# A change to a kernel

A Trainium2 kernel in Tile. Each change is traced through the code before it is run; then its result is given, and at the end why.

## The reference

~~~python
import jax, jax.numpy as jnp
from jax import lax
import numpy as np
D_MODEL = 1024
BATCH = 1
SEQ = 512
DEPTH = 1
CHUNK = 64
D_RNN = 1280
RNN_HEADS = 20
RNN_HEAD_DIM = D_RNN // RNN_HEADS
CONV_WIDTH = 4
LRU_C = 8.0
D_SGU = 1024
SGU_GROUPS = 8
SGU_GROUP_DIM = D_SGU // SGU_GROUPS
SGU_BLOCK = 128
N_BRANCH = 2
D_FF = 4 * D_MODEL
D_IN = 2 * D_RNN + 2 * D_SGU + N_BRANCH * D_MODEL
EPS = 1e-6
kernel_name = "hybrid_rglru_sgu_gated_encoder"
def rmsnorm(x, g):
    xf = x.astype(jnp.float32)
    y = xf * lax.rsqrt(jnp.mean(xf * xf, axis=-1, keepdims=True) + EPS)
    return (y * g.astype(jnp.float32)).astype(x.dtype)
def layernorm(x, g, b):
    xf = x.astype(jnp.float32)
    mu = jnp.mean(xf, axis=-1, keepdims=True)
    xc = xf - mu
    y = xc * lax.rsqrt(jnp.mean(xc * xc, axis=-1, keepdims=True) + EPS)
    return (y * g.astype(jnp.float32) + b.astype(jnp.float32)).astype(x.dtype)
def causal_depthwise_conv(x, w, b):
    s = x.shape[1]
    xp = jnp.pad(x, ((0, 0), (CONV_WIDTH - 1, 0), (0, 0)))
    y = b
    for k in range(CONV_WIDTH):
        y = y + xp[:, k:k + s, :] * w[k]
    return y
def rg_lru(x, w_a, b_a, w_x, b_x, lam):
    bsz, s, _ = x.shape
    xh = x.reshape(bsz, s, RNN_HEADS, RNN_HEAD_DIM)
    r = jax.nn.sigmoid(jnp.einsum('bshi,hij->bshj', xh, w_a) + b_a).reshape(bsz, s, D_RNN)
    i = jax.nn.sigmoid(jnp.einsum('bshi,hij->bshj', xh, w_x) + b_x).reshape(bsz, s, D_RNN)
    log_a = (-LRU_C * r.astype(jnp.float32)) * jax.nn.softplus(-lam.astype(jnp.float32))
    a = jnp.exp(log_a)
    norm = jnp.sqrt(-jnp.expm1(2.0 * log_a))
    u = norm * (i * x).astype(jnp.float32)
    def combine(left, right):
        a_l, b_l = left
        a_r, b_r = right
        return a_l * a_r, a_r * b_l + b_r
    _, h = lax.associative_scan(combine, (a, u), axis=1)
    return h.astype(x.dtype)
def spatial_gating(u, v, w_s, b_s, ln_g, ln_b):
    bsz, s, _ = u.shape
    nblk = s // SGU_BLOCK
    v = layernorm(v, ln_g, ln_b)
    vb = v.reshape(bsz, nblk, SGU_BLOCK, SGU_GROUPS, SGU_GROUP_DIM)
    chunk_id = jnp.arange(SGU_BLOCK) // CHUNK
    mask = (chunk_id[:, None] >= chunk_id[None, :]).astype(w_s.dtype)
    mixed = jnp.einsum('gts,bnsgc->bntgc', w_s * mask, vb)
    mixed = mixed + jnp.transpose(b_s)[None, None, :, :, None]
    return u * mixed.reshape(bsz, s, D_SGU)
def hybrid_layer(x, norm_mix_g, w_in, conv_w, conv_b, lru_w_a, lru_b_a, lru_w_x, lru_b_x,
                 lru_lambda, sgu_ln_g, sgu_ln_b, sgu_w_s, sgu_b_s, w_branch_a, w_branch_b,
                 w_out, norm_ffn_g, w_up, w_down):
    h = rmsnorm(x, norm_mix_g)
    proj = jnp.einsum('bsd,de->bse', h, w_in)
    cuts = np.cumsum([D_RNN, D_RNN, D_SGU, D_SGU, D_MODEL])
    x_rnn, g_rnn, u, v, gate_a, gate_b = jnp.split(proj, cuts, axis=-1)
    xr = causal_depthwise_conv(x_rnn, conv_w, conv_b)
    ya = rg_lru(xr, lru_w_a, lru_b_a, lru_w_x, lru_b_x, lru_lambda) * jax.nn.gelu(g_rnn)
    ya = jnp.einsum('bsr,rd->bsd', ya, w_branch_a)
    yb = spatial_gating(jax.nn.gelu(u), jax.nn.gelu(v), sgu_w_s, sgu_b_s, sgu_ln_g, sgu_ln_b)
    yb = jnp.einsum('bsc,cd->bsd', yb, w_branch_b)
    merged = jax.nn.sigmoid(gate_a) * ya + jax.nn.sigmoid(gate_b) * yb
    x = x + jnp.einsum('bsd,de->bse', merged, w_out)
    h2 = rmsnorm(x, norm_ffn_g)
    f = jnp.square(jax.nn.relu(jnp.einsum('bsd,df->bsf', h2, w_up)))
    return x + jnp.einsum('bsf,fd->bsd', f, w_down)
def setup_inputs(seed: int = 0) -> dict:
    key = jax.random.key(seed)
    ks = jax.random.split(key, 24)
    f32 = jnp.float32
    def nrm(k, shape, scale):
        return jax.random.normal(k, shape, f32) * scale
    a_c = jax.random.uniform(ks[7], (DEPTH, D_RNN), f32, 0.9, 0.999)
    a0 = a_c ** (1.0 / LRU_C)
    lru_lambda = jnp.log(a0) - jnp.log1p(-a0)
    return {
        "x": nrm(ks[0], (BATCH, SEQ, D_MODEL), 1.0),
        "norm_mix_g": 1.0 + nrm(ks[1], (DEPTH, D_MODEL), 0.02),
        "w_in": nrm(ks[2], (DEPTH, D_MODEL, D_IN), D_MODEL ** -0.5),
        "conv_w": nrm(ks[3], (DEPTH, CONV_WIDTH, D_RNN), CONV_WIDTH ** -0.5),
        "conv_b": nrm(ks[4], (DEPTH, D_RNN), 0.02),
        "lru_w_a": nrm(ks[5], (DEPTH, RNN_HEADS, RNN_HEAD_DIM, RNN_HEAD_DIM), RNN_HEAD_DIM ** -0.5),
        "lru_b_a": nrm(ks[6], (DEPTH, RNN_HEADS, RNN_HEAD_DIM), 0.02),
        "lru_w_x": nrm(ks[8], (DEPTH, RNN_HEADS, RNN_HEAD_DIM, RNN_HEAD_DIM), RNN_HEAD_DIM ** -0.5),
        "lru_b_x": nrm(ks[9], (DEPTH, RNN_HEADS, RNN_HEAD_DIM), 0.02),
        "lru_lambda": lru_lambda,
        "sgu_ln_g": 1.0 + nrm(ks[10], (DEPTH, D_SGU), 0.02),
        "sgu_ln_b": nrm(ks[11], (DEPTH, D_SGU), 0.02),
        "sgu_w_s": nrm(ks[12], (DEPTH, SGU_GROUPS, SGU_BLOCK, SGU_BLOCK), SGU_BLOCK ** -0.5),
        "sgu_b_s": 1.0 + nrm(ks[13], (DEPTH, SGU_GROUPS, SGU_BLOCK), 0.02),
        "w_branch_a": nrm(ks[14], (DEPTH, D_RNN, D_MODEL), D_RNN ** -0.5),
        "w_branch_b": nrm(ks[15], (DEPTH, D_SGU, D_MODEL), D_SGU ** -0.5),
        "w_out": nrm(ks[16], (DEPTH, D_MODEL, D_MODEL), D_MODEL ** -0.5),
        "norm_ffn_g": 1.0 + nrm(ks[17], (DEPTH, D_MODEL), 0.02),
        "w_up": nrm(ks[18], (DEPTH, D_MODEL, D_FF), D_MODEL ** -0.5),
        "w_down": nrm(ks[19], (DEPTH, D_FF, D_MODEL), D_FF ** -0.5),
        "final_norm_g": 1.0 + nrm(ks[20], (D_MODEL,), 0.02),
    }
def reference(x, norm_mix_g, w_in, conv_w, conv_b, lru_w_a, lru_b_a, lru_w_x, lru_b_x,
              lru_lambda, sgu_ln_g, sgu_ln_b, sgu_w_s, sgu_b_s, w_branch_a, w_branch_b,
              w_out, norm_ffn_g, w_up, w_down, final_norm_g):
    for l in range(DEPTH):
        x = hybrid_layer(x, norm_mix_g[l], w_in[l], conv_w[l], conv_b[l], lru_w_a[l], lru_b_a[l],
                         lru_w_x[l], lru_b_x[l], lru_lambda[l], sgu_ln_g[l], sgu_ln_b[l],
                         sgu_w_s[l], sgu_b_s[l], w_branch_a[l], w_branch_b[l], w_out[l],
                         norm_ffn_g[l], w_up[l], w_down[l])
    return rmsnorm(x, final_norm_g)
_first_inputs = setup_inputs
def setup_inputs(seed=0):
    import zlib
    import numpy as np
    out = dict(_first_inputs(seed))
    spreads = {}
    factors = {'norm_mix_g': 3.885,
     'lru_b_a': 60.502,
     'lru_b_x': 51.103,
     'sgu_ln_g': 36.175,
     'sgu_ln_b': 33.39,
     'sgu_b_s': 29.128,
     'norm_ffn_g': 14.147,
     'final_norm_g': 8.813,
     'conv_b': 7.129}
    for name, (base, spread) in spreads.items():
        noise = np.random.default_rng([zlib.crc32(name.encode()), seed]).standard_normal(out[name].shape)
        drawn = base * np.exp(spread * noise) if base else spread * noise
        out[name] = __import__('jax').numpy.asarray(drawn.astype(out[name].dtype))
    for name, factor in factors.items():
        out[name] = (out[name] * factor).astype(out[name].dtype)
    return out
_narrow_inputs = setup_inputs
def setup_inputs(seed=0):
    out = dict(_narrow_inputs(seed))
    wider = {'conv_b': 3.97,
     'lru_b_a': 4.02,
     'lru_b_x': 4.13,
     'sgu_ln_g': 4.03,
     'sgu_ln_b': 4.03,
     'sgu_b_s': 4.01,
     'final_norm_g': 3.35}
    for name, times in wider.items():
        mean = out[name].mean()
        out[name] = (mean + times * (out[name] - mean)).astype(out[name].dtype)
    return out
_drawn_inputs = setup_inputs
def setup_inputs(seed=0):
    import zlib
    import numpy as np
    out = dict(_drawn_inputs(seed))
    spreads = {}
    factors = {}
    for name, (base, spread) in spreads.items():
        noise = np.random.default_rng([zlib.crc32(name.encode()), seed]).standard_normal(out[name].shape)
        drawn = base * np.exp(spread * noise) if base else spread * noise
        out[name] = __import__('jax').numpy.asarray(drawn.astype(out[name].dtype))
    for name, factor in factors.items():
        out[name] = (out[name] * factor).astype(out[name].dtype)
    return out
~~~

## The kernel

This version passes the check below. Parts that the changes do not touch are left out, as marked.

~~~python
from contextlib import ExitStack
import numpy as np
import concourse.bass as bass
import concourse.tile as tile
from concourse import mybir
from concourse.masks import make_identity
from concourse._compat import with_exitstack
F32 = mybir.dt.float32
F32R = mybir.dt.float32r
AF = mybir.ActivationFunctionType
ALU = mybir.AluOpType
P = 128
T = 512
D = 1024
KT = D // P
R = 1280
RT = R // P
NB = T // P
G = 8
FF = 4096
NCH = 4
FT = FF // NCH // P
# ... lines 23 to 28 stand in the diff
)
ORDER = [(s[:-1], int(s[-1])) for s in ORDER.split()]
C_GMIX = 0
C_GFFN = C_GMIX + KT
C_CW = C_GFFN + KT
C_CB = C_CW + 4 * RT
C_BA = C_CB + RT
C_BX = C_BA + RT
C_LAM = C_BX + RT
C_BS = C_LAM + RT
NPAR = C_BS + G
PRODUCTS = ("p1", "p2", "p5", "p6", "p3", "p7", "p4")
HK = KT // 2
HT = T // 2
# ... lines 43 to 70 stand in the diff
    pad = padp.tile([P, 424], F32, name="pad")
    nc.gpsimd.memset(pad[:, 0:8], 0.0)
    x_stack, t_stack = ExitStack(), ExitStack()
    xp = x_stack.enter_context(tc.tile_pool(name="xp", bufs=24, side="right", reuse_waits="tile"))
    tp = t_stack.enter_context(tc.tile_pool(name="tp", bufs=51, reuse_waits="tile"))
    def t2(name, dt=F32, shape=None):
        return tp.tile(shape or [P, T], dt, tag="t2", name=name)
    def tx(name, dt=F32):
        return xp.tile([P, T], dt, tag="tx", name=name)
    def psum(name):
        return ps.tile([P, T], F32, tag="ps", name=name)
    par_sb = const.tile([P, NPAR], F32, name="par_sb")
    def pc(i):
        return par_sb[:, i : i + 1]
    nc.scalar.dma_start(out=par_sb, in_=par)
    ones = const.tile([P, P], F32, name="ones")
    nc.vector.memset(ones, 1.0 / D)
    warm = psum("warm")
    for _ in range(WARM):
        nc.tensor.matmul(warm[:, 0:P], ones, ones, start=True, stop=True)
    eps_t = const.tile([P, 1], F32, name="eps_t")
    nc.vector.memset(eps_t, EPS)
    first_table = const.tile([P, 1], F32, name="first_table")
    nc.scalar.activation(first_table, eps_t, AF.Sqrt)
    def split(src, hi, lo, scale=None):
        if scale is None:
            nc.scalar.activation(hi, src, AF.Copy)
            nc.vector.tensor_tensor(out=lo, in0=src, in1=hi.bitcast(F32), op=ALU.subtract)
        else:
            nc.scalar.activation(hi, src, AF.Copy, scale=scale)
            nc.vector.scalar_tensor_tensor(
                out=lo, in0=src, scalar=scale, in1=hi.bitcast(F32), op0=ALU.mult, op1=ALU.subtract
            )
    def parts(name, src, scale=None, shape=None, new=None):
        if new is None:
            hi, lo = t2(f"{name}h", F32R, shape), t2(f"{name}l", F32R, shape)
        else:
            hi, lo = new(f"{name}h", F32R), new(f"{name}l", F32R)
        split(src, hi, lo, scale)
        return hi, lo
    now = [0]
    due = {}
    mp = [None]
    def later(n, fn):
        due.setdefault(now[0] + n, []).append(fn)
    def tick():
# ... lines 117 to 173 stand in the diff
            nc.gpsimd.dma_start(out=lo, in_=src, accum_op=ALU.add)
        else:
            w = UB * P // pieces
            for i in range(pieces):
                sl = slice(i * w, (i + 1) * w)
                split(src[:, sl], hi[:, sl], lo[:, sl])
        ready[n] = (hi, lo)
    prep = [None]
    def ahead_of(n, whole):
        if prep[0] is not None:
            prep[0](n, whole)
    def item():
        n = pos[0]
# ... lines 187 to 199 stand in the diff
    def blocks(n=1):
        if block[0] == UB:
            block[:] = [0, item()]
        sl = slice(block[0] * P, (block[0] + n) * P)
        block[0] += n
        return block[1][0][:, sl], block[1][1][:, sl]
    def mm3(acc, lhs, rhs, start, stop):
        nc.tensor.matmul(acc, lhs[0], rhs[0], start=start, stop=False)
        nc.tensor.matmul(acc, lhs[0], rhs[1], start=False, stop=False)
        nc.tensor.matmul(acc, lhs[1], rhs[0], start=False, stop=stop)
    def col_tile(name, mov):
        acc = psum(name)
# ... lines 212 to 215 left out
    xts = [t2(f"xt{k}") for k in range(KT)]
    def load_x(k):
        nc.sync.dma_start(out=xts[k], in_=xT[k])
# ... lines 219 to 226 left out
    for k in range(5, KT):
        load_x(k)
    xg = [None] * KT
    ssq = t2("ssq")
# ... lines 231 to 242 left out
    r_tok = const.tile([P, NB], F32, name="r_tok")
# ... lines 244 to 251 left out
        nc.tensor.matmul(ms_b, ones, ssq, start=True, stop=True)
# ... lines 253 to 255 left out
        nc.scalar.activation(r_b, ms_b, AF.Sqrt, bias=eps_t)
# ... lines 257 to 259 left out
        acc = [psum(f"{name}{h}_{b}") for b in range(NB)]
# ... lines 261 to 273 left out
    def first(k):
# ... lines 275 to 287 left out
    rstd = const.tile([P, NB], F32, name="rstd")
# ... lines 289 to 292 left out
    def v_stats():
        for b in range(NB):
            nc.vector.bn_aggr(out=mv[:, b, :], in_=stats[:, b, :, :].rearrange("p a c -> p (a c)"))
        nc.scalar.activation(rstd, mv[:, :, 1], AF.Sqrt, bias=eps_t)
        nc.vector.reciprocal(rstd, rstd)
    def u_out(h, acc):
        for b in range(NB):
            nc.scalar.activation(u_t[b][h], acc[b], AF.Gelu_apprx_tanh, scale=r_tok[:, b : b + 1])
# ... lines 301 to 303 left out
    ident = const.tile([P, P], F32, name="ident")
    def side_loads():
        for i in range(2):
            for h in range(2):
                t = ln_sb[i][h] = t2(f"ln{i}_{h}")
                nc.scalar.dma_start(out=t, in_=ln[i : i + 1, h * T : (h + 1) * T].partition_broadcast(P))
        make_identity(nc, ident)
    def ws_in(i):
        raw = t2(f"wsr{i}")
        nc.scalar.dma_start(out=raw, in_=wsT[:, i * T : (i + 1) * T])
        nc.gpsimd.memset(raw.rearrange("p (g t) -> p g t", t=P)[64:128, :, 0:64], 0.0)
        later(1, lambda: ws.append(parts(f"ws{i}", raw)))
    def lw_in(i):
        raw = t2(f"lwr{i}")
        nc.scalar.dma_start(out=raw, in_=lruw[:, i * T : (i + 1) * T])
        later(1, lambda: lw.append(parts(f"lw{i}", raw)))
    def lru_block(j, n):
        s = (j % 2) * 2 + n
        return tuple(a[:, s * P : (s + 1) * P] for a in lw[j // 2])
    sp = const.tile([P, RT], F32, name="sp")
    ea = const.tile([P, RT], F32, name="ea")
    q = const.tile([P, RT], F32, name="q")
    q2 = const.tile([P, RT], F32, name="q2")
# ... lines 327 to 333 stand in the diff
        nc.vector.tensor_scalar(out=q, in0=ea, scalar1=2.0, scalar2=None, op0=ALU.add)
        nc.vector.reciprocal(q, q)
        nc.vector.tensor_tensor(out=q, in0=q, in1=ea, op=ALU.mult)
        nc.vector.tensor_tensor(out=q2, in0=q, in1=q, op=ALU.mult)
        nc.vector.memset(sp, 1.0 / 17.0)
        for n in range(15, 0, -2):
            nc.vector.tensor_tensor(out=sp, in0=sp, in1=q2, op=ALU.mult)
            nc.vector.tensor_scalar(out=sp, in0=sp, scalar1=1.0 / n, scalar2=None, op0=ALU.add)
        nc.vector.tensor_tensor(out=sp, in0=sp, in1=q, op=ALU.mult)
        nc.vector.tensor_scalar(out=q, in0=lam, scalar1=-1.0, scalar2=0.0, op0=ALU.mult, op1=ALU.max)
        nc.vector.scalar_tensor_tensor(out=sp, in0=sp, scalar=2.0, in1=q, op0=ALU.mult, op1=ALU.add)
        nc.vector.tensor_scalar(out=cneg, in0=sp, scalar1=-8.0, scalar2=None, op0=ALU.mult)
        nc.vector.tensor_scalar(out=cpos, in0=sp, scalar1=8.0, scalar2=None, op0=ALU.mult)
    vn = {}
    def norm_v(g):
        h, c0 = divmod(g * P, T)
        t = t2(f"vn{g}", F32, [P, NB, P])
        for b in range(NB):
            nc.vector.tensor_scalar(
                out=t[:, b, :], in0=v_t[b][h][:, c0 : c0 + P], scalar1=mv[:, b, 0:1], scalar2=rstd[:, b : b + 1],
                op0=ALU.subtract, op1=ALU.mult,
            )
        gl, bl = (ln_sb[i][h][:, c0 : c0 + P].unsqueeze(1).broadcast_to([P, NB, P]) for i in range(2))
        nc.vector.tensor_tensor(out=t, in0=t, in1=gl, op=ALU.mult)
        nc.vector.tensor_tensor(out=t, in0=t, in1=bl, op=ALU.add)
        vn[g] = parts(f"vn{g}", t, None, [P, NB, P])
    yb = [None] * G
    def mix(g):
        h, c0 = divmod(g * P, T)
        wg = tuple(a[:, (g % 4) * P : (g % 4 + 1) * P] for a in ws[g // 4])
        acc = psum(f"mix{g}")
        mm3(acc, wg, vn.pop(g), True, True)
        ybt = t2(f"ybt{g}", F32, [P, NB, P])
        for b in range(NB):
            nc.vector.scalar_tensor_tensor(
                out=ybt[:, b, :], in0=acc[:, b * P : (b + 1) * P], scalar=pc(C_BS + g),
                in1=u_t[b][h][:, c0 : c0 + P], op0=ALU.add, op1=ALU.mult,
            )
        def turn():
            tr = psum(f"ybT{g}")
            for b in range(NB):
# ... lines 375 to 380 stand in the diff
    later(2, decay)
    later(3, lambda: ws_in(0))
    acc = tok_half("v", 1)
    v_out(1, acc)
    v_stats()
    for g in range(G):
        later(1 + g - g // 4, lambda g=g: norm_v(g))
    later(1, lambda: ws_in(1))
    later(5, lambda: lw_in(0))
    acc = tok_half("u", 0)
    u_out(0, acc)
    acc = tok_half("u", 1)
    u_out(1, acc)
    for g in range(G):
        later(1 + g, lambda g=g: mix(g))
    h_t, ya = [None] * RT, [None] * RT
    def x_out(j, acc):
        xrp = tp.tile([P, T + 4], F32, tag="xrp", name=f"xrp{j}", bufs=2)
        nc.gpsimd.memset(xrp[:, 0:4], 0.0)
        nc.vector.tensor_tensor(out=xrp[:, 4:], in0=acc, in1=r_b, op=ALU.mult)
        xr = t2(f"xr{j}")
        nc.vector.tensor_scalar(
            out=xr, in0=xrp[:, 1 : 1 + T], scalar1=pc(C_CW + j), scalar2=pc(C_CB + j), op0=ALU.mult, op1=ALU.add
        )
        for k in range(1, 4):
            nc.vector.scalar_tensor_tensor(
                out=xr, in0=xrp[:, 1 + k : 1 + k + T], scalar=pc(C_CW + k * RT + j), in1=xr, op0=ALU.mult, op1=ALU.add
            )
        ya_, yb_ = t2(f"xra{j}", F32R), t2(f"xrb{j}", F32R)
        lo_h, hi_h = slice(0, 64), slice(64, P)
        nc.scalar.activation(ya_[lo_h], xr[lo_h], AF.Copy)
# ... lines 412 to 414 left out
        xs = (ya_, yb_)
# ... lines 416 to 419 left out
        acc = [psum(f"gate{j}_{n}") for n in range(2)]
# ... lines 421 to 426 left out
        for dst, n, src, o, c in (
            (rg, 0, lo_h, lo_h, C_BA), (rg, 1, hi_h, hi_h, C_BA), (ig, 0, hi_h, lo_h, C_BX), (ig, 1, lo_h, hi_h, C_BX)
        ):
            nc.scalar.activation(dst[o], acc[n][src], AF.Sigmoid, bias=par_sb[o, c + j : c + j + 1])
        a, s, w = t2(f"a{j}"), t2(f"s{j}"), t2(f"w{j}")
        nc.scalar.activation(a, rg, AF.Exp, scale=cneg[:, j : j + 1])
        nc.scalar.activation(s, rg, AF.Tanh, scale=cpos[:, j : j + 1])
# ... lines 434 to 444 left out
    def g_out(j, acc):
# ... lines 446 to 448 left out
        def prod():
            nc.vector.tensor_tensor(out=gr, in0=gr, in1=h_t[j], op=ALU.mult)
            ya[j] = parts(f"ya{j}", gr)
        later(5, prod)
    sig = {}
    mg = [None] * KT
    def gate_out(kind, j, acc):
        gs = sig[kind, j] = t2(f"{kind}s{j}")
        nc.vector.tensor_tensor(out=gs, in0=acc, in1=r_b, op=ALU.mult)
        nc.scalar.activation(gs, gs, AF.Sigmoid)
    def branch_b_out(j, acc):
        gs = sig["gb", j]
        nc.vector.tensor_tensor(out=gs, in0=acc, in1=gs, op=ALU.mult)
    def branch_a_out(j, acc):
        gs = sig["ga", j]
        nc.vector.tensor_tensor(out=gs, in0=acc, in1=gs, op=ALU.mult)
        nc.vector.tensor_tensor(out=gs, in0=gs, in1=sig["gb", j], op=ALU.add)
        mg[j] = parts(f"mg{j}", gs)
    for kind, j in ORDER:
        acc = col_tile(f"{kind}{j}", {"bb": yb, "ba": ya}.get(kind, xg))
        if kind == "x":
            x_out(j, acc)
        elif kind == "g":
            g_out(j, acc)
        elif kind == "bb":
            branch_b_out(j, acc)
        elif kind == "ba":
            branch_a_out(j, acc)
        else:
# ... lines 478 to 495 stand in the diff
            sq = t2(f"sqb{j}")
# ... lines 497 to 568 stand in the diff
            src = a_[c][f"a{th + 1}{kh + 1}"]
            hi = mp[0].tile([P, HK, HT], F32R, tag="fhfl"[2 * kh : 2 * kh + 2], name=f"fw{kh}{th}", bufs=2)
            lo = los[:, th]
            split(src, hi, lo)
            whole_f[kh, th] = (hi, lo)
# ... lines 574 to 582 stand in the diff
        first = q in ("p1", "p2", "p5")
        if first:
            bank[k] = [(pd if k == "d" else pe).tile([P, T], F32, tag=k, name=f"{q}{c}_{j}") for j in range(2)]
        w = [item(), None]
        fh, fl = fac[c, q]
        def mm(j, h):
            for kk in range(2 * h, 2 * h + 2):
                lhs = tuple(x[:, kk, j * P : (j + 1) * P] for x in (fh, fl))
                rhs = tuple(x[:, (kk - 2 * h) * T : (kk - 2 * h + 1) * T] for x in w[h])
                for n, (li, ri) in enumerate(((0, 0), (0, 1), (1, 0))):
                    nc.tensor.matmul(
                        bank[k][j], lhs[li], rhs[ri], start=first and kk == 0 and n == 0,
                        stop=kk == HK - 1 and n == 2, skip_group_check=True,
                    )
        mm(0, 0)
        mm(1, 0)
        w[1] = item()
        mm(0, 1)
        mm(1, 1)
        th, nh = {"p1": (0, 0), "p2": (0, 0), "p5": (1, 1), "p6": (0, 1), "p3": (0, 1), "p7": (1, 1), "p4": (1, 0)}[q]
# ... lines 603 to 614 stand in the diff
        def mm(b, half, k, w):
            fh, fl = (x[:, 2 * half + k, b % 2 * P : (b % 2 + 1) * P] for x in whole_f[kh, b // 2])
            wh, wl = (x[:, k * T : (k + 1) * T] for x in w)
            for n, (l, r) in enumerate(((fh, wh), (fh, wl), (fl, wh))):
                nc.tensor.matmul(
                    bank[b], l, r, start=kh == 0 and half == 0 and k == 0 and n == 0, stop=kh == 1 and half == 1 and k == 1 and n == 2
                )
        if kh == 0 or nh == 0 and not end:
            for k in range(2):
                for b in range(NB):
                    mm(b, half, k, w)
        if not end:
            return
        for b in range(NB):
            for i in range(1 - nh, 2):
                for k in range(2):
# ... lines 631 to 637 stand in the diff
                    finish(b)
    gfin, og = [None], [None, None]
    s3 = const.tile([P, NB, 2], F32, name="s3")
    r3 = const.tile([P, NB], F32, name="r3")
    def square(b, h):
        if h == 0 and b % 2 == 0:
            og[b // 2] = mp[0].tile([P, 2, 2, T], F32, tag="fa", name=f"o{b // 2}", bufs=4)
        x = xk[b][h]
        nc.scalar.activation(og[b // 2][:, b % 2, h], x, AF.Square, accum_out=s3[:, b, h : h + 1])
        nc.vector.tensor_tensor(out=x, in0=x, in1=gfin[0][:, h * T : (h + 1) * T], op=ALU.mult)
    def finish(b):
        r = r3[:, b : b + 1]
        nc.vector.tensor_tensor(out=r, in0=s3[:, b, 0:1], in1=s3[:, b, 1:2], op=ALU.add)
        nc.scalar.activation(r, r, AF.Sqrt, bias=eps_t, scale=1.0 / D)
        nc.vector.reciprocal(r, r)
        for h in range(2):
            o = og[b // 2][:, b % 2, h]
            nc.vector.tensor_scalar(out=o, in0=xk[b][h], scalar1=r, scalar2=None, op0=ALU.mult)
            (nc.sync, nc.scalar)[h].dma_start(out=out[b * P : (b + 1) * P, h * T : (h + 1) * T], in_=o)
# ... lines 657 to 672 stand in the diff
            down(*step[1:])
    assert pos[0] == len(items) and block[0] == UB
def _blocks(w, cols):
    k = w.shape[0] // P
    return [w[i * P : (i + 1) * P, c : c + P] for c in cols for i in range(k)]
def _layout(i):
    w_in, w_a, w_b, w_o, w_up, w_dn = (
        np.asarray(i[n])[0] for n in ("w_in", "w_branch_a", "w_branch_b", "w_out", "w_up", "w_down")
    )
    o_g, o_u, o_v, o_ga, o_gb = R, 2 * R, 2 * R + D, 2 * R + 2 * D, 2 * R + 3 * D
    bl = []
    for o in (o_v, o_u):
        for h in range(2):
            for k in range(KT):
                bl += [w_in[k * P : (k + 1) * P, o + h * T + c * P : o + h * T + (c + 1) * P] for c in range(4)]
    srcs = {"x": (w_in, 0), "g": (w_in, o_g), "ga": (w_in, o_ga), "gb": (w_in, o_gb), "bb": (w_b, 0), "ba": (w_a, 0)}
    for kind, j in ORDER:
# ... lines 690 to 697 stand in the diff
    for n, name in enumerate(("lru_w_a", "lru_w_x")):
        w = np.asarray(i[name])[0]
        for j in range(RT):
            for s in (slice(0, 64), slice(64, P)):
                lruw[s, 2 * j, n * 64 : n * 64 + 64] = w[2 * j]
                lruw[s, 2 * j + 1, 64 - n * 64 : P - n * 64] = w[2 * j + 1]
    def cols(a):
        return np.asarray(a).reshape(-1, P).T
    par = np.concatenate(
        [
            cols(i["norm_mix_g"]), cols(i["norm_ffn_g"]), cols(i["conv_w"]),
            cols(i["conv_b"]), cols(i["lru_b_a"]), cols(i["lru_b_x"]), cols(i["lru_lambda"]), cols(i["sgu_b_s"]),
        ],
        axis=1,
    )
# ... lines 713 to 718 stand in the diff
        "par": par,
        "ln": np.concatenate([np.asarray(i["sgu_ln_g"]), np.asarray(i["sgu_ln_b"]), np.asarray(i["final_norm_g"])[None]], axis=0),
    }
def kernel(**inputs):
    import concourse.bacc as bacc
    from concourse.bass_utils import run_bass_kernel_spmd
    nc = bacc.Bacc("TRN2", target_bir_lowering=False, num_devices=1)
    arrays, args = {}, []
    for name, a in _layout(inputs).items():
        a = np.ascontiguousarray(a)
        arrays[f"in_{name}"] = a
        args.append(nc.dram_tensor(f"in_{name}", a.shape, mybir.dt.from_np(a.dtype), kind="ExternalInput").ap())
    args.append(nc.dram_tensor("out_y", (T, D), F32, kind="ExternalOutput").ap())
    with tile.TileContext(nc, schedule_with_timeline_sim=True) as tc:
        trunk(tc, *args)
    r = run_bass_kernel_spmd(nc, [arrays], core_ids=[0])
    return np.asarray(r.results[0]["out_y"])[None]
~~~

## The check

Each version is built for the chip and then run in the instruction-level simulator with its race detector on. The run must end, and the outputs must be finite and agree with the reference within bounds. A version can fail by a data race, a semaphore race, a deadlock, NaN or inf, wrong values, a read of memory that it has not written, or a refusal by the build. The simulator fills memory that was never written with NaN and refuses most reads of bytes that still belong to an earlier tile. Tile gives a tile its slot at its first write; tiles of one tag take their slots in the order in which the code first writes them, while other ready work may be reordered; a deadlock over slots is found when the kernel is built. The race detector takes semaphore waits and drains, with what follows from them, as order. Queue order serves between TensorE's matmuls and transposes, except in the row-tile case below; on another engine it does not order a compute instruction's write after an earlier compute instruction's read, whatever the distance. It also counts as data races, when nothing orders them, two engines on one PSUM bank and 32-partition quadrant, reads included; two matmuls from different row tiles of one tiling mode into one bank and quadrant; and two Pool instructions in which different Q7 cores both read or both write the same 16 partitions, the cores being counted from each operand's start partition. A wait on an engine's compute instruction covers its earlier compute instructions. Most reads of SBUF or PSUM bytes last written under another tensor's name are refused, padding included.

## Change 1, to the kernel above

~~~diff
--- before.py
+++ after.py
@@ -23,6 +23,7 @@
 EPS = 1e-6
 UB = 8
 WARM = 10
+NRAW = 3
 ORDER = (
     "gb0 x0 gb1 g0 gb2 x1 gb3 g1 gb4 x2 bb0 g2 bb1 x3 gb5 g3 bb2 x4 gb6 g4 bb3 x5 gb7 g5 bb4 x6 ga0 g6 "
     "bb5 x7 ga1 g7 bb6 x8 ga2 g8 bb7 x9 ga3 g9 ga4 ga5 ga6 ga7 ba0 ba1 ba2 ba3 ba4 ba5 ba6 ba7"
@@ -43,28 +44,21 @@
 AHEAD = 120
 def mlp_steps():
     steps = [("up", 0, j) for j in range(FT)]
-    for c in range(NCH):
-        more = [("up", c + 1, j) for j in range(FT)] if c + 1 < NCH else []
-        if c + 1 == NCH:
-            steps += [("whole", c, kh, nh, half) for nh in range(2) for kh in range(2) for half in range(2)]
-            break
-        order = PRODUCTS
-        for q in order:
-            if c + 2 == NCH and q == "p4":
-                steps += more
-                more = []
-            steps.append(("dn", c, q))
-            n = 2 if c + 2 == NCH and q == "p3" else 1
-            steps += more[:n]
-            more = more[n:]
-        steps += more
+    for c in range(NCH - 2):
+        for q in PRODUCTS:
+            steps += [("dn", c, q), ("pr", c + 1, q)]
+    c = NCH - 2
+    for s in "d1 u1 u2 d2 u5 u6 d5 u3 d6 u7 d3 u4 d7 d4".split():
+        steps.append(("dn", c, f"p{s[1]}") if s[0] == "d" else ("pr", c + 1, f"p{s[1]}"))
+    steps += [("whole", c + 1, kh, nh, half) for nh in range(2) for kh in range(2) for half in range(2)]
     return steps
 @with_exitstack
-def trunk(ctx: ExitStack, tc: tile.TileContext, xT, wall, wdn, lruw, wsT, par, ln, out):
+def trunk(ctx: ExitStack, tc: tile.TileContext, xT, wall, wup, wdn, lruw, wsT, par, ln, out):
     nc = tc.nc
     n_units = wall.shape[0]
     const = ctx.enter_context(tc.tile_pool(name="const", bufs=1))
-    wp = ctx.enter_context(tc.tile_pool(name="wp", bufs=3))
+    wp = ctx.enter_context(tc.tile_pool(name="wp", bufs=1))
+    dp = ctx.enter_context(tc.tile_pool(name="dp", bufs=1, space=bass.MemoryType.DRAM))
     ps_stack = ExitStack()
     ps = ps_stack.enter_context(tc.tile_pool(name="ps", bufs=8, space=bass.MemoryType.PSUM, reuse_waits="tile"))
     padp = ctx.enter_context(tc.tile_pool(name="padp", bufs=1, side="right"))
@@ -117,57 +111,88 @@
         now[0] += 1
         for fn in due.pop(now[0], []):
             fn()
-    n_first = n_units - NCH * FT
-    items = [("u", u) for u in range(n_first)]
+    n_first = n_units - FT
+    items = [("u", u) for u in range(n_units)]
     steps = mlp_steps()
-    for s in steps:
-        if s[0] == "up":
-            items.append(("u", n_first + s[1] * FT + s[2]))
-        elif s[0] == "whole":
+    for s in steps[FT:]:
+        if s[0] == "whole":
             items.append(("w", s[1], f"b{s[2] + 1}{s[3] + 1}", s[4]))
         else:
-            items += [("d", s[1], s[2], h) for h in range(2)]
+            items += [(s[0], s[1], s[2], h) for h in range(2)]
     raws, ready, summed = {}, {}, set()
-    dn_raw = {}
+    held_dn = {}
     pos = [0]
+    QUADS = ("b11", "b21", "b12", "b22")
+    t_up = {}
+    def quad_dn(c, q, h):
+        return wdn[c, 2 * QUADS.index(q) + h]
+    def quad_up(c, q, h):
+        return wup[c - 1, 2 * QUADS.index(q) + h]
+    def presum(c, h, step):
+        name = lambda t: f"t_up{c}{t}{h}"
+        if step == 0:
+            for t in ("t1", "t3"):
+                t_up[c, t, h] = dp.tile([P, UB * P], F32, tag=name(t), name=name(t))
+                nc.sync.dma_start(out=t_up[c, t, h], in_=quad_up(c, "b12", h))
+        elif step == 1:
+            for t, q in (("t1", "b11"), ("t3", "b22")):
+                nc.gpsimd.dma_start(out=t_up[c, t, h], in_=quad_up(c, q, h), accum_op=ALU.add, max_dma_last_dim=UB * P * 4)
+        else:
+            t, src, q = (("t2", "t1", "b22"), ("t4", "t2", "b21"))[(step - 2) // 2]
+            if step % 2 == 0:
+                t_up[c, t, h] = dp.tile([P, UB * P], F32, tag=name(t), name=name(t))
+                nc.sync.dma_start(out=t_up[c, t, h], in_=t_up[c, src, h])
+            else:
+                nc.gpsimd.dma_start(out=t_up[c, t, h], in_=quad_up(c, q, h), accum_op=ALU.add, max_dma_last_dim=UB * P * 4)
     def load_item(n, pieces=1):
-        if n >= len(items) or items[n][0] != "u" or n in raws:
+        if n >= len(items) or n in raws:
             return
-        u = items[n][1]
-        raws[n] = wp.tile([P, UB * P], F32, tag="wraw", name=f"wraw{u}")
+        kind = items[n][0]
+        if kind == "u":
+            src = wall[items[n][1]]
+        else:
+            _, c, q, h = items[n]
+            if kind == "w":
+                src = quad_dn(c, q, h)
+            elif kind == "dn":
+                src = quad_dn(c, {"p1": "b11", "p2": "b21", "p5": "b12", "p6": "b22", "p3": "b22", "p7": "b11", "p4": "b21"}[q], h)
+            elif q in ("p1", "p2", "p3"):
+                src = quad_up(c, {"p1": "b11", "p2": "b21", "p3": "b22"}[q], h)
+            else:
+                src = t_up[c, {"p5": "t1", "p6": "t2", "p7": "t3", "p4": "t4"}[q], h]
+        if kind == "dn" and q in ("p1", "p5", "p7"):
+            if q == "p7":
+                raws[n] = held_dn[c, "p1", h]
+                return
+            raws[n] = held_dn[c, q, h] = mp[0].tile([P, UB * P], F32, tag="r" + q, name=f"r{c}{q}{h}", bufs=2)
+        else:
+            raws[n] = wp.tile([P, UB * P], F32, tag="wraw", name=f"wraw{n}", bufs=NRAW)
         w = UB * P // pieces
         for i in range(pieces):
-            nc.sync.dma_start(out=raws[n][:, i * w : (i + 1) * w], in_=wall[u][:, i * w : (i + 1) * w])
-    def load_down(c, j):
-        if c >= NCH:
-            return
-        q, h = ("b11", "b21", "b12", "b22")[j // 2], j % 2
-        t = dn_raw[c, q, h] = mp[0].tile([P, 2 * T], F32, tag="raw", name=f"raw{c}{q}{h}", bufs=8)
-        nc.sync.dma_start(out=t, in_=wdn[c, j])
+            nc.sync.dma_start(out=raws[n][:, i * w : (i + 1) * w], in_=src[:, i * w : (i + 1) * w])
     def sum_item(n):
-        if n >= len(items) or items[n][0] != "d" or n in summed:
+        if n >= len(items) or items[n][0] != "dn" or n in summed:
             return
         summed.add(n)
         _, c, q, h = items[n]
-        terms = {
-            "p5": ("b12", "b12", "b11"), "p6": ("b12", "b22", "b12"), "p7": ("b11", "b12", "b11"), "p4": ("b21", "b21", "b12")
-        }.get(q)
-        if terms:
-            out_, in0, in1 = (dn_raw[c, x, h] for x in terms)
-            nc.vector.tensor_tensor(out=out_, in0=in0, in1=in1, op=ALU.subtract)
+        if q in ("p1", "p2", "p3"):
+            return
+        b11, s = held_dn[c, "p1", h], held_dn[c, "p5", h]
+        if q == "p7":
+            nc.vector.tensor_tensor(out=b11, in0=s, in1=b11, op=ALU.subtract)
+        else:
+            nc.vector.tensor_tensor(out=s, in0=s, in1=b11 if q == "p5" else raws[n], op=ALU.add)
     def by_dma(n):
-        return n >= n_first + FT and items[n][0] == "u"
+        return items[n][0] == "pr" and items[n][3] == 0
     def split_item(n, pieces=1):
         if n >= len(items) or n in ready:
             return
+        sum_item(n)
         hi = wp.tile([P, UB * P], F32R, tag="whi", name=f"whi{n}", bufs=4)
         lo = wp.tile([P, UB * P], F32R, tag="wlo", name=f"wlo{n}", bufs=4)
-        if items[n][0] == "u":
-            src = raws.pop(n)
-        else:
-            _, c, q, h = items[n]
-            sum_item(n)
-            src = dn_raw[c, {"b11": "b11", "b21": "b21", "b12": "b12", "b22": "b22", "p1": "b11", "p2": "b21", "p5": "b12", "p6": "b12", "p3": "b22", "p7": "b11", "p4": "b21"}[q], h]
+        src = raws.pop(n)
+        if items[n][0] == "dn" and items[n][2] in ("p6", "p4"):
+            src = held_dn[items[n][1], "p5", items[n][3]]
         if by_dma(n):
             nc.scalar.activation(hi, src, AF.Copy)
             nc.scalar.activation(lo, hi.bitcast(F32), AF.Copy, scale=-1.0)
@@ -187,13 +212,14 @@
         pos[0] += 1
         ready.pop(n - 1, None)
         ahead = 3 if n < n_first - 1 else 4
-        for i in range(6):
+        far = 6 if n < n_first - 1 else 7
+        for i in range(far - 1):
             ahead_of(n + i, i < 3)
             if i < ahead:
                 split_item(n + i)
-            else:
+            elif i < 5:
                 sum_item(n + i)
-        for i in range(ahead, 6):
+        for i in range(ahead, far):
             load_item(n + i)
         return ready[n]
     block = [UB, None]
@@ -327,7 +353,7 @@
     cneg = const.tile([P, RT], F32, name="cneg")
     cpos = const.tile([P, RT], F32, name="cpos")
     def decay():
-        lam = wp.tile([P, RT], F32, tag="wraw", name="lam")
+        lam = wp.tile([P, RT], F32, tag="wraw", name="lam", bufs=NRAW)
         nc.sync.dma_start(out=lam, in_=par[:, C_LAM : C_LAM + RT])
         nc.scalar.activation(ea, lam, AF.Abs)
         nc.scalar.activation(ea, ea, AF.Exp, scale=-1.0)
@@ -375,6 +401,9 @@
                 nc.tensor.transpose(tr[:, b * P : (b + 1) * P], ybt[:, b, :], ident)
             yb[g] = parts(f"yb{g}", tr)
         later(2, turn)
+    for i in range(2 * (NCH - 1)):
+        for step in range(6):
+            later(10 + 8 * i + 2 * step, lambda i=i, step=step: presum(1 + i // 2, i % 2, step))
     acc = tok_half("v", 0, first)
     v_out(0, acc)
     later(1, side_loads)
@@ -478,18 +507,19 @@
             gate_out(kind, j, acc)
         tick()
     x_stack.close()
-    x2p = ctx.enter_context(tc.tile_pool(name="x2p", bufs=24, side="right", reuse_waits="tile"))
-    def t2x(name, dt=F32):
-        return x2p.tile([P, T], dt, tag="t2x", name=name)
-    x2, x2g = [], []
+    x2p = ctx.enter_context(tc.tile_pool(name="x2p", bufs=6, side="right", reuse_waits="tile"))
+    def t2x(name, dt=F32, shape=None):
+        return x2p.tile(shape or [P, HK, T], dt, tag="t2x", name=name)
+    x2 = [t2x(f"x2_{k}") for k in range(2)]
+    xh, xl = zip(*[(t2x(f"x2h{k}", F32R), t2x(f"x2l{k}", F32R)) for k in range(2)])
+    x2g = [(xh[k // HK][:, k % HK, :], xl[k // HK][:, k % HK, :]) for k in range(KT)]
     ssq2 = t2("ssq2")
     for j in range(KT):
-        xt = t2x(f"xres{j}")
+        xt = x2[j // HK][:, j % HK, :]
         nc.scalar.dma_start(out=xt, in_=xT[j])
         acc = col_tile(f"o{j}", mg)
         nc.vector.tensor_tensor(out=xt, in0=acc, in1=xt, op=ALU.add)
-        x2g.append(parts(f"x2{j}", xt, pc(C_GFFN + j), new=t2x))
-        x2.append(xt)
+        split(xt, *x2g[j], pc(C_GFFN + j))
         if j == 0:
             nc.scalar.activation(ssq2, xt, AF.Square)
         else:
@@ -497,72 +527,149 @@
             nc.scalar.activation(sq, xt, AF.Square)
             nc.gpsimd.tensor_tensor(out=ssq2, in0=ssq2, in1=sq, op=ALU.add)
         tick()
-    r2_b = const.tile([P, T], F32, name="r2_b")
+    r2, n2 = r_tok, rstd
     def rms_ffn():
         ms2 = pe.tile([P, T], F32, tag="e", name="ms2")
-        nc.tensor.matmul(ms2, ones, ssq2, start=True, stop=True)
-        nc.scalar.activation(r2_b, ms2, AF.Sqrt, bias=eps_t)
-        nc.vector.reciprocal(r2_b, r2_b)
+        for b in range(NB):
+            nc.tensor.matmul(
+                ms2[:, 2 * b : 2 * b + 2], ssq2[:, b * P : (b + 1) * P], ones[:, 0:2], start=True, stop=True
+            )
+        ms = ms2[:, 0 : 2 * NB].rearrange("p (b c) -> p b c", c=2)[:, :, 0]
+        nc.vector.tensor_scalar(out=r2, in0=ms, scalar1=EPS, scalar2=None, op0=ALU.add)
+        nc.vector.reciprocal(r2, r2)
+        nc.vector.tensor_scalar(out=n2, in0=r2, scalar1=-1.0, scalar2=None, op0=ALU.mult)
     later(1, rms_ffn)
     xk = [[None, None] for _ in range(NB)]
     def turn_x2(b, h):
         tr = pe.tile([P, T], F32, tag="e", name=f"x2T{b}_{h}")
         for i in range(HK):
-            nc.tensor.transpose(tr[:, i * P : (i + 1) * P], x2[h * HK + i][:, b * P : (b + 1) * P], ident)
+            nc.tensor.transpose(tr[:, i * P : (i + 1) * P], x2[h][:, i, b * P : (b + 1) * P], ident)
         xk[b][h] = mp[0].tile([P, T], F32, tag="xk", name=f"xk{b}_{h}", bufs=2 * NB)
         nc.scalar.activation(xk[b][h], tr, AF.Copy)
-    made = [0] * NCH
-    def up_out(c, j, name, acc):
-        a = a_[c]
-        made[c] += 1
+    made = set()
+    def hidden_tiles(c):
+        for kh in range(2):
+            t = mp[0].tile([P, 2, HK, HT], F32, tag="fa", name=f"f{c}_{kh}", bufs=4)
+            a_[c][f"a1{kh + 1}"], a_[c][f"a2{kh + 1}"] = t[:, 0], t[:, 1]
+            a_[c][kh] = t
+    def up_out(j, acc):
         kh, kk = divmod(j, HK)
-        if kk == 0:
-            t = mp[0].tile([P, 2, HK, HT], F32, tag="fa", name=name, bufs=4)
-            a[f"a1{kh + 1}"], a[f"a2{kh + 1}"] = t[:, 0], t[:, 1]
-            a[kh] = t
-        t = a[kh][:, :, kk, :]
-        nc.vector.scalar_tensor_tensor(
-            out=t, in0=acc.rearrange("p (a t) -> p a t", a=2), scalar=0.0,
-            in1=r2_b.rearrange("p (a t) -> p a t", a=2), op0=ALU.max, op1=ALU.mult,
-        )
+        t = a_[0][kh][:, :, kk, :]
+        y = acc.rearrange("p (a t) -> p a t", a=2)
+        nc.vector.tensor_scalar(out=t, in0=y, scalar1=0.0, scalar2=None, op0=ALU.max)
         nc.scalar.activation(t, t, AF.Square)
+        if kk == HK - 1:
+            made.update([(0, f"a1{kh + 1}"), (0, f"a2{kh + 1}")])
     def up(c, j):
-        acc = pu.tile([P, T], F32, tag="up", name=f"up{c}_{j}")
+        if j == 0:
+            hidden_tiles(0)
+        tag = ("ud", "ue")[j % 2]
+        acc = pu.tile([P, T], F32, tag=tag, name=f"up{c}_{j}")
         for k in range(KT):
             mm3(acc, blocks(), x2g[k], k == 0, k == KT - 1)
-        if c == 0:
-            later(1, lambda: up_out(c, j, f"f{c}_{j}", acc))
-            later(1, lambda: turn_x2(*divmod(j, 2)))
-        else:
-            up_out(c, j, f"f{c}_{j}", acc)
-        load_down(*divmod(c * FT + j, FT))
+        later(1, lambda: up_out(j, acc))
+        if j < HK:
+            later(1, lambda: [turn_x2(j, h) for h in range(2)])
+        if j == 5:
+            later(1, x_sums)
         tick()
+        if j == FT - 1:
+            tick()
+            x_last()
+    xf = {}
+    def x_quad(i, k):
+        return x2[k][:, :, i * HT : (i + 1) * HT]
+    def x_sums():
+        for k in range(KT):
+            t = x2[k // HK][:, k % HK, :]
+            nc.scalar.activation(t, t, AF.Copy, scale=pc(C_GFFN + k))
+        a11, a21, a12, a22 = x_quad(0, 0), x_quad(1, 0), x_quad(0, 1), x_quad(1, 1)
+        y = xf["y"] = mp[0].tile([P, HK, HT], F32, tag="fs", name="xs", bufs=1)
+        nc.vector.tensor_tensor(out=y, in0=a22, in1=a21, op=ALU.subtract)
+        xf["p5"] = tuple(mp[0].tile([P, HK, HT], F32R, tag=f"x5{n}", name=f"x5{n}", bufs=1) for n in "hl")
+        split(y, *xf["p5"])
+        nc.vector.tensor_tensor(out=a22, in0=a11, in1=a21, op=ALU.subtract)
+        nc.vector.scalar_tensor_tensor(out=y, in0=y, scalar=-1.0, in1=a11, op0=ALU.mult, op1=ALU.subtract)
+        t = t2x("x6", F32R, [P, 2, HK, HT])
+        xf["p6"] = (t[:, 0], t[:, 1])
+        split(y, *xf["p6"])
+        nc.vector.scalar_tensor_tensor(out=y, in0=a12, scalar=-1.0, in1=y, op0=ALU.mult, op1=ALU.subtract)
+        for q, i, k in (("p1", 0, 0), ("p2", 0, 1), ("p4", 1, 1), ("p7", 1, 0)):
+            xf[q] = tuple(t[k][:, :, i * HT : (i + 1) * HT] for t in (xh, xl))
+    def x_last():
+        split(x_quad(1, 1), *xf["p7"])
+        t = t2x("x3", F32R, [P, 2, HK, HT])
+        xf["p3"] = (t[:, 0], t[:, 1])
+        split(xf["y"], *xf["p3"])
+    ubank = {}
+    def product(c, q):
+        k = {"p1": "ud", "p6": "ud", "p7": "ud", "p4": "ud", "p2": "ue", "p5": "ue", "p3": "ue"}[q]
+        first = q in ("p1", "p2", "p5")
+        if q == "p1":
+            hidden_tiles(c)
+        if first:
+            ubank[k] = [pu.tile([P, T], F32, tag=k, name=f"{q}u{c}_{j}") for j in range(2)]
+        fh, fl = xf[q]
+        a = a_[c]
+        for h in range(2):
+            w = item()
+            for i in range(2):
+                acc = ubank[k][h][:, i * HT : (i + 1) * HT]
+                for kk in range(HK):
+                    sl = slice((i * HK + kk) * P, (i * HK + kk + 1) * P)
+                    for n, (l, r) in enumerate(((w[0], fh), (w[0], fl), (w[1], fh))):
+                        nc.tensor.matmul(
+                            acc, l[:, sl], r[:, kk, :], start=first and i == 0 and kk == 0 and n == 0,
+                            stop=kk == HK - 1 and n == 2, skip_group_check=True,
+                        )
+            d, e = (ubank.get(x, (None, None))[h] for x in ("ud", "ue"))
+            def half(t):
+                return t[:, 2 * h : 2 * h + 2, :].rearrange("p a t -> p (a t)")
+            with tc.high_priority(offset=AHEAD):
+                if q in ("p1", "p6", "p5"):
+                    nc.scalar.activation(half(a[{"p1": "a11", "p6": "a12", "p5": "a22"}[q]]), e if q == "p5" else d, AF.Copy)
+                elif q == "p4":
+                    nc.vector.tensor_scalar(out=half(a["a21"]), in0=d, scalar1=0.0, scalar2=None, op0=ALU.max)
+                else:
+                    x = half(a[{"p2": "a11", "p3": "a12", "p7": "a22"}[q]])
+                    nc.vector.tensor_tensor(out=x, in0=d if q == "p7" else e, in1=x, op=ALU.add)
+        x = {"p2": "a11", "p3": "a12", "p7": "a22", "p4": "a21"}.get(q)
+        if x:
+            if q == "p4":
+                nc.scalar.activation(a[x], a[x], AF.Square)
+            else:
+                nc.vector.scalar_tensor_tensor(
+                    out=a[x], in0=a[x], scalar=0.0, in1=a[x], op0=ALU.max if q == "p2" else ALU.min, op1=ALU.mult
+                )
+            made.add((c, x))
     fsum, fac, bank = set(), {}, {}
     def factor_sum(c, q):
         if (c, q) in fsum:
             return
         fsum.add((c, q))
         a = a_[c]
-        if q in ("p5", "p6"):
-            a["s" + q[1]] = mp[0].tile([P, HK, HT], F32, tag="fs", name=f"s{c}{q}", bufs=2)
-        for out_, in0, in1, op in {
-            "p5": [("s5", "a21", "a22", ALU.add)],
-            "p6": [("s6", "s5", "a11", ALU.subtract)],
-            "p3": [("a12", "a12", "s6", ALU.subtract)],
-            "p7": [("a11", "a11", "a21", ALU.subtract)],
-        }.get(q, []):
-            nc.vector.tensor_tensor(out=a[out_], in0=a[in0], in1=a[in1], op=op)
+        if q == "p5":
+            s = a["s"] = mp[0].tile([P, HK, HT], F32, tag="fs", name=f"s{c}", bufs=1)
+            nc.vector.tensor_tensor(out=s, in0=a["a22"], in1=a["a21"], op=ALU.subtract)
+        elif q == "p6":
+            s = a["s"]
+            nc.vector.scalar_tensor_tensor(out=s, in0=s, scalar=-1.0, in1=a["a11"], op0=ALU.mult, op1=ALU.subtract)
+        elif q == "p3":
+            x = a["a12"]
+            nc.vector.scalar_tensor_tensor(out=x, in0=x, scalar=-1.0, in1=a["s"], op0=ALU.mult, op1=ALU.subtract)
+        elif q == "p7":
+            nc.vector.tensor_tensor(out=a["a11"], in0=a["a11"], in1=a["a21"], op=ALU.subtract)
     def factor(c, q):
         if (c, q) in fac:
             return
         factor_sum(c, q)
-        src = a_[c][{"p1": "a11", "p2": "a12", "p5": "s5", "p6": "s6", "p3": "a12", "p7": "a11", "p4": "a22"}[q]]
+        src = a_[c][{"p1": "a11", "p2": "a12", "p5": "s", "p6": "s", "p3": "a12", "p7": "a11", "p4": "a22"}[q]]
         hi, lo = (mp[0].tile([P, HK, HT], F32R, tag=f"f{x}", name=f"f{x}{c}{q}", bufs=2) for x in "hl")
         split(src, hi, lo)
         fac[c, q] = (hi, lo)
     whole_f, held = {}, []
     def factor_whole(c, kh):
-        if (kh, 0) in whole_f or made[c] < (kh + 1) * HK:
+        if (kh, 0) in whole_f or not made.issuperset([(c, f"a1{kh + 1}"), (c, f"a2{kh + 1}")]):
             return
         los = mp[0].tile([P, 2, HK, HT], F32R, tag="fa", name=f"lw{kh}", bufs=4)
         for th in range(2):
@@ -574,9 +681,10 @@
     def hidden(n, whole):
         if whole and n < len(items) and items[n][0] == "w":
             factor_whole(items[n][1], int(items[n][2][1]) - 1)
-        if n < len(items) and items[n][0] == "d" and items[n][3] == 0:
+        if n < len(items) and items[n][0] == "dn" and items[n][3] == 0:
             c, q = items[n][1:3]
-            if made[c] >= (HK if q == "p1" else FT):
+            need = {"p1": ["a11"], "p2": ["a12"]}.get(q, ["a11", "a12", "a21", "a22"])
+            if made.issuperset([(c, x) for x in need]):
                 (factor if whole else factor_sum)(c, q)
     def down(c, q):
         k = {"p1": "d", "p6": "d", "p7": "d", "p4": "d", "p2": "e", "p5": "e", "p3": "e"}[q]
@@ -603,12 +711,18 @@
         for j in range(2):
             x = xk[2 * th + j][nh]
             with tc.high_priority(offset=AHEAD):
-                nc.vector.tensor_tensor(out=x, in0=bank[k][j], in1=x, op=ALU.add)
+                b = 2 * th + j
+                nc.vector.scalar_tensor_tensor(
+                    out=x, in0=bank[k][j], scalar=(n2 if nh else r2)[:, b : b + 1], in1=x, op0=ALU.mult, op1=ALU.add
+                )
     def whole(c, kh, nh, half):
         w = item()
+        if kh == 0 and half == 0 and nh == 0:
+            gfin[0] = mp[0].tile([P, D], F32, tag="rp1", name="gfin", bufs=2)
+            nc.scalar.dma_start(out=gfin[0], in_=ln[2:3, :].partition_broadcast(P))
         if kh == 0 and half == 0:
             for b in range(NB):
-                pool, tag = ((pe, "e"), (pd, "d"), (pu, "up"))[nh * (1 + b // 2)]
+                pool, tag = ((pe, "e"), (pu, "ue"), (pd, "d"), (pu, "ud"))[2 * nh + b // 2]
                 bank[b] = pool.tile([P, T], F32, tag=tag, name=f"w{nh}_{b}")
         end = kh == 1 and half == 1
         held.append(w)
@@ -631,7 +745,9 @@
                     mm(b, i, k, held[i - 2])
             x = xk[b][nh]
             with tc.high_priority(offset=AHEAD):
-                nc.vector.tensor_tensor(out=x, in0=bank[b], in1=x, op=ALU.add)
+                nc.vector.scalar_tensor_tensor(
+                    out=x, in0=bank[b], scalar=r2[:, b : b + 1], in1=x, op0=ALU.mult, op1=ALU.add
+                )
                 square(b, nh)
             if nh == 1:
                 with tc.high_priority(offset=AHEAD * (b + 2)):
@@ -657,16 +773,16 @@
     t_stack.close()
     ps_stack.close()
     pd = ctx.enter_context(tc.tile_pool(name="pd", bufs=2, space=bass.MemoryType.PSUM, reuse_waits="tile"))
-    pe = ctx.enter_context(tc.tile_pool(name="pe", bufs=4, space=bass.MemoryType.PSUM, reuse_waits="tile"))
+    pe = ctx.enter_context(tc.tile_pool(name="pe", bufs=2, space=bass.MemoryType.PSUM, reuse_waits="tile"))
     pu = ctx.enter_context(tc.tile_pool(name="pu", bufs=2, space=bass.MemoryType.PSUM, reuse_waits="tile"))
     mp[0] = ctx.enter_context(tc.tile_pool(name="mp", bufs=1, reuse_waits="tile"))
-    gfin[0] = mp[0].tile([P, D], F32, tag="gfin", name="gfin")
-    nc.scalar.dma_start(out=gfin[0], in_=ln[2:3, :].partition_broadcast(P))
     a_ = [{} for _ in range(NCH)]
     prep[0] = hidden
     for step in steps:
         if step[0] == "up":
             up(*step[1:])
+        elif step[0] == "pr":
+            product(*step[1:])
         elif step[0] == "whole":
             whole(*step[1:])
         else:
@@ -690,8 +806,9 @@
         w, o = srcs[kind]
         bl += _blocks(w, [o + j * P])
     bl += _blocks(w_o, range(0, D, P))
-    bl += _blocks(w_up, range(0, FF, P))
+    bl += _blocks(w_up, range(0, FF // NCH, P))
     wall = np.stack(bl).reshape(-1, UB, P, P).transpose(0, 2, 1, 3).reshape(-1, P, UB * P)
+    wup = w_up.reshape(2, 4, P, NCH, 2, 2, 2, P)[:, :, :, 1:].transpose(3, 4, 0, 5, 2, 6, 1, 7).reshape(NCH - 1, 8, P, UB * P)
     wdn = w_dn.reshape(NCH, 2, 2, 2, P, 2, T).transpose(0, 1, 5, 2, 4, 3, 6).reshape(NCH, 2, 2, 2, P, 2 * T)
     wdn = wdn.transpose(0, 2, 1, 3, 4, 5).reshape(NCH, 8, P, 2 * T)
     lruw = np.zeros((P, 2 * RT, P), np.float32)
@@ -713,6 +830,7 @@
     return {
         "xT": np.asarray(i["x"])[0].T.reshape(KT, P, T),
         "wall": wall,
+        "wup": wup,
         "wdn": wdn,
         "lruw": lruw.reshape(P, -1),
         "wsT": np.asarray(i["sgu_w_s"])[0].transpose(2, 0, 1).reshape(P, -1),
~~~

### Trace

1. The hunks, in order:
- `NRAW = 3`.
- `mlp_steps` emits eight `up`, then `dn`/`pr` pairs, then `whole`.
- A `wup` input and a DRAM pool `dp` appear.
- `presum` builds `t_up` in DRAM. `load_item` feeds every kind. `raw` gives way to `wraw` plus held tags `rp1` and `rp5`.
- `item` looks up to 6 ahead.
- `x2p` becomes six 8 KiB tiles.
- `r2_b` becomes per-token `r2`/`n2`, stored in `r_tok`/`rstd`.
- `product` computes chunks 1 to 3 of the up projection by seven products into `ud`/`ue`.
- Factor signs change. `gfin` moves to `rp1`. `_layout` gains `wup`.

2. Is the up-product algebra right? Take quads aij of x and bij of W.
- `presum` gives t1 = b12+b11, t3 = b12+b22, t2 = t1+b22, t4 = t2+b21.
- `x_sums` gives p5 = a22-a21, then p6 = -y-a11 = a21-a22-a11, then y = -a12-p6 for p3. It also writes a11-a21 into x_quad(1,1) for p7.
- This is Winograd's scheme with the second column of C negated: `ud` runs P1, P1+P6, +P7, +a22·t4; `ue` holds P2, then P5, then P5+P3.
- a11 = P1+P2 is C11. a12 = U2+P5+P3 is -C12. a22 = U3+P5 is -C22. a21 = U3+a22·t4 is C21.
- The final op is max·self for `p2`, min·self for `p3`/`p7`, and Square after max for `p4`. min(-C,0)·(-C) equals relu(C)². The signs close.

3. Down products: s = a22-a21, then -s-a11, then a12 = -a12-s, then a11-a21. The weights are p5 = b12+b11, p6 = +b22, p7 = s-b11 = b12+b22, p4 = +b21. p7 precedes p4 in `PRODUCTS` and in "d7 d4", so `s` is still t2 when p7 reads it. The nh=1 outputs are negated and meet `n2`; nh=0 meets `r2`. p4 goes to (1,0) with `r2`. Correct.

4. Moving the norm: relu(r·y)² = r²·relu(y)². `r2` is 1/(ms+EPS) per token. The matmul puts tokens on PSUM partitions with `ones` = 1/D, two columns per block, and `[:, :, 0]` picks four. Each `start=True` clears bits only, as the Trainium skill's PSUM page states, so earlier blocks' data stay readable. `r_tok`'s and `rstd`'s printed uses are in `u_out`, `v_stats` and `norm_v`, all earlier.

5. `wup` layout: axes (k half, kk, P, chunk, n half, h, i, col) transpose to (chunk, n half, k half, h, P, i, kk, col). The row index is 4n+2k+h, and `QUADS` with b21 = 1 and b12 = 2 agrees. `product` slices `(i * HK + kk) * P` and writes ff block 2h+i, which `half(t)` takes as 2h:2h+2. Agrees. `wall` keeps the first 1024 columns for chunk 0.

6. PSUM. `pd` 2, `pe` 2, `pu` two tags of 2: 8 banks. In `product`, does i=1 with `start=False` read stale bits? The i=0 start clears the bank on all four quadrants, so columns 256..511 overwrite on their first write and set bits; p6, p7, p4 then add. p5 takes a fresh `ue` tile after p2's is read. `whole` uses e, ue, then d, ud, two each. ACT and DVE reads between accumulations touch the same tile, so Tile orders them by bank.

7. `x2p` has six slots for eight tiles; does `x6` get one? First come x2_0, x2_1, xh0, xl0, xh1, xl1. x2_0 holds a11 and a21; its last reader is the stt forming `y` for p6, emitted before `split(y, *xf["p6"])`. It frees, and x6 ([P,2,4,256], 8 KiB) fits. x2_1's last reader is `split(x_quad(1, 1), *xf["p7"])`, emitted before `x3`'s first write. Frees.

8. Does anything still need overwritten x data? The turns run in the ticks of j=0..3 and read unscaled x2; the in-place scaling runs in j=5's tick. `x_last` overwrites xh/xl's second token half of k=0 after j=7's matmuls are emitted; the write waits as a WAR. p4 reads xh[1]'s second half, untouched.

9. Prefetch slots. At n ≥ n_first-1, splits cover n..n+3 and loads n+4..n+6: three raws for `NRAW = 3`. Before that, splits reach n+2 and loads n+3..n+5: three. At the change n = n_first-1, item n+3 was loaded by the previous call (up to n+4). Fine. The i=4 sum needs n+4, loaded by the previous call (up to n+5). Can p6's sum overtake p5's split on the same `s`? p5 is four items nearer, so split in an earlier call. `sum_item` runs before `raws.pop`. Closed.

10. `rp1`, two slots. From dn p7 h0 at index 0, the next chunk's p1 h0 is index 8, loaded at index 2, when splits have reached 5; p7's splits (0, 1) are emitted. `rp5` frees at p4, long before the next p5. `gfin` comes after d7. No cycle.

11. `fa`, four slots: chunk c and c+1 hold two each. `hidden_tiles(2)` follows dn 0 p4's factor. `lw0` is first requested at d4 h0's item (i=2), after p4's split at i=0. `fs` with one slot: `xs` is last read in `x_last`, and s0, for dn p5, comes in the lookahead at item 3 after the ups. Good.

12. Readiness: `made` gets (0,a11) at j=3 and (0,a12) in j=7's tick. dn 0 p2 is item 4 after, p5 item 8. Later chunks finish `pr` before their `dn`. `fac[c, q]` exists when `down` reads it.

13. `t_up` timing: the last `presum` is due at tick 10+40+10 = 60. `ORDER` gives 52 ticks, the output projection 8 and the ups 8, so 68 even without `tok_half`; chunk 1's are due by tick 28. Loads start in the ups or later. The DRAM read-modify-write chain on one tile is ordered by Tile's tracking; the skill's DMA page demands a semaphore wait, which Tile supplies. `accum_op` on `nc.gpsimd` is SWDGE, as required. `max_dma_last_dim` is not otherwise printed; nothing shown refuses it.

14. Space: mp is 32+4+8+16+16+16 = 92 KiB, wp 44, x2p 48, plus a few of constants: about 190, well under 208. Item count: `product` and `down` use two each, `whole` one, so the final assert holds.

15. Forecast: no fault follows from the printed lines. The riskiest access is x6 taking x2_0's slot while up still runs; it closes because a11's last reader, the stt into `y`, precedes `split(y, *xf["p6"])`. What remains is the build's handling of the DRAM accumulates.

Verdict before the run: it passes the check (chance of passing: 82 in 100).

### Result

The version passed the check.

## Why change 1 passed

A near version gave wrong values:

~~~text
output 0 (1, 512, 1024): relative error 6.586e-01 (under 2e-2 is asked for); farthest at (0, 126, 663): -24.755910873413086 for 11.332772254943848
~~~

From that version to this one:

~~~diff
--- before.py
+++ after.py
@@ -620,5 +620,5 @@
                     for n, (l, r) in enumerate(((w[0], fh), (w[0], fl), (w[1], fh))):
                         nc.tensor.matmul(
-                            acc, l[:, sl], r[:, kk, :], start=first and kk == 0 and n == 0,
+                            acc, l[:, sl], r[:, kk, :], start=first and i == 0 and kk == 0 and n == 0,
                             stop=kk == HK - 1 and n == 2, skip_group_check=True,
                         )
~~~

It could most easily have broken in `product`, where two column halves (`i` = 0, 1) of one PSUM bank accumulate across several products. The tile `[P, T]` in F32 is 2 KiB, one bank.

The rule comes from the Trainium skill's PSUM page: a starting matmul clears the written bits of the whole bank on the quadrants it writes, not the data. A later non-starting matmul overwrites where the bit is clear and adds where it is set. With `first and i == 0 and kk == 0 and n == 0`, the bank is cleared once. The `i` = 1 half finds its bits clear and overwrites, and p6, p7, p4 and p3 then add.

The near version lacked `i == 0`. Its `i` = 1 start cleared the bits of columns 0 to 255 after `i` = 0 had filled them. The data survived, so the copies of p1 and p5 and the add of p2 still read right values. But p6's first matmul on those columns overwrote P1, and p3's overwrote P5.

That spoils `a12`, `a22` and `a21` in the even hidden blocks of chunks 1 to 3, which gives finite wrong values: relative error 6.586e-01. The farthest element, token 126, lies in the first token half, which `a12` feeds. The message does not name the bank, but the two versions differ only in that condition.

On a chip. No chip run of this version is shown, and a pass in the simulator leaves that open.

The trace in hindsight. The forecast was right. Step 6 decided it: it asked whether `i` = 1 with `start=False` reads stale bits, and closed this by the single clear at `i` = 0, with p6, p7 and p4 adding afterwards. That is the very line the near version lacked, though the last step ranked the `x6` slot as riskier.

Steps 13, 7 and 11 hold a slip, none of which changes a conclusion. Step 13 counts 8 ticks for the ups, but `up` ticks a second time at `j == FT - 1`, so they give 9 and the total is 52+8+9 = 69, still past the last `presum` at tick 60. Step 7 lists `x2_1` second, but by first write it comes fourth, after `xh0` and `xl0`, since nothing writes it before j=4. Step 11 puts p4's split at i=0 of d4 h0's item, but the lookahead emits it two items earlier, at d7 h0's item. Recounted: mp 32+16+4+16+8+16 = 92 KiB, wp 12+16+16 = 44, x2p 48; three raws per call.

The pass settles step 13's doubt: the build accepts `max_dma_last_dim` and the DRAM accumulates. Step 4 leaned on left-out lines for other uses of `r_tok` and `rstd`; step 13's bound holds without the ticks in `tok_half`.

To carry over. When several accumulation groups share one PSUM bank by column halves and later products add to them, check that only the first matmul issued in that bank starts, since a second start makes the other half's next matmul overwrite its sum.
